# Expert pass: the gathered tokens are turned and scaled in two halves, in separate PSUM banks, with the up-projection reordered to start on the first half

A Trainium2 kernel in raw Bass, reviewed for correctness before it was run.

## The reference

~~~python
import jax, jax.numpy as jnp
from jax import lax
import numpy as np
D_MODEL = 1024
BATCH = 1
SEQ = 256
DEPTH = 2
CHUNK = 64
MIX_WIDTH = D_MODEL
A_HEADS = 4
A_DK = 128
A_DV = 128
B_HEADS = 4
B_DK = 64
B_DV = 128
GLA_RANK = 16
GLA_TAU = 16.0
C_HEADS = 4
C_DK = 64
C_DV = 128
ROPE_BASE = 10000.0
D_WIDTH = 512
D_BLOCKS = 8
D_BLOCK_DIM = D_WIDTH // D_BLOCKS
D_CONV = 4
RGLRU_C = 8.0
MOE_GROUPS = 4
MOE_EXPERTS_PER_GROUP = 8
MOE_N_EXPERTS = MOE_GROUPS * MOE_EXPERTS_PER_GROUP
MOE_TOPK = 2
MOE_DFF = 512
N_EVEN = (DEPTH + 1) // 2
N_ODD = DEPTH // 2
EPS = 1e-6
EVEN_SPLITS = (A_HEADS * A_DK, A_HEADS * A_DK, A_HEADS * A_DV, A_HEADS * A_DV,
               B_HEADS * B_DK, B_HEADS * B_DK, B_HEADS * B_DV, GLA_RANK, B_HEADS * B_DV)
EVEN_IN = sum(EVEN_SPLITS)
ODD_SPLITS = (C_HEADS * C_DK, C_HEADS * C_DK, C_HEADS * C_DV, C_HEADS * C_DV, D_WIDTH, D_WIDTH)
ODD_IN = sum(ODD_SPLITS)
kernel_name = 'hybrid_hgrn2_gla_retnet_rglru_hmoe'
def rms_norm(x, w):
    xf = x.astype(jnp.float32)
    y = xf * lax.rsqrt(jnp.mean(xf * xf, axis=-1, keepdims=True) + EPS)
    return (y * w.astype(jnp.float32)).astype(x.dtype)
def split_cols(t, sizes):
    return jnp.split(t, [int(c) for c in np.cumsum(sizes)[:-1]], axis=-1)
def split_heads(t, n_heads):
    B, L, _ = t.shape
    return t.reshape(B, L, n_heads, -1).transpose(0, 2, 1, 3)
def merge_heads(t):
    B, H, L, d = t.shape
    return t.transpose(0, 2, 1, 3).reshape(B, L, H * d)
def head_norm(o, w, center):
    if center:
        o = o - jnp.mean(o, axis=-1, keepdims=True)
    o = o * lax.rsqrt(jnp.mean(o * o, axis=-1, keepdims=True) + EPS)
    H, dv = o.shape[1], o.shape[3]
    return o * w.astype(jnp.float32).reshape(1, H, 1, dv)
def rope(t, pos):
    half = t.shape[-1] // 2
    inv = ROPE_BASE ** (-jnp.arange(half, dtype=jnp.float32) / half)
    ang = pos[:, None] * inv[None, :]
    cos, sin = jnp.cos(ang), jnp.sin(ang)
    t1, t2 = t[..., :half], t[..., half:]
    return jnp.concatenate([t1 * cos - t2 * sin, t1 * sin + t2 * cos], axis=-1)
def chunked_gla(q, k, v, log_g):
    B, H, L, dk = q.shape
    dv = v.shape[-1]
    n = L // CHUNK
    def to_chunks(t):
        return jnp.moveaxis(t.astype(jnp.float32).reshape(B, H, n, CHUNK, t.shape[-1]), 2, 0)
    causal = jnp.tril(jnp.ones((CHUNK, CHUNK), dtype=bool))[:, :, None]
    def step(S, blk):
        qc, kc, vc, gc = blk
        b = jnp.cumsum(gc, axis=2)
        b_last = b[:, :, -1:, :]
        o_inter = jnp.einsum('bhtd,bhdv->bhtv', qc * jnp.exp(b), S)
        rel = jnp.where(causal, b[:, :, :, None, :] - b[:, :, None, :, :], -jnp.inf)
        scores = jnp.einsum('bhtd,bhsd,bhtsd->bhts', qc, kc, jnp.exp(rel))
        o_intra = jnp.einsum('bhts,bhsv->bhtv', scores, vc)
        S = jnp.exp(b_last)[:, :, 0, :, None] * S + jnp.einsum(
            'bhsd,bhsv->bhdv', kc * jnp.exp(b_last - b), vc)
        return S, o_inter + o_intra
    S0 = jnp.zeros((B, H, dk, dv), jnp.float32)
    _, o = lax.scan(step, S0, (to_chunks(q), to_chunks(k), to_chunks(v), to_chunks(log_g)))
    return jnp.moveaxis(o, 0, 2).reshape(B, H, L, dv)
def even_mixer(h, w_in, lb, gla_w_up, gla_b_up, hgrn_norm_w, gla_norm_w, w_out):
    proj = (h @ w_in).astype(jnp.float32)
    a_q, a_f, a_i, a_g, b_q, b_k, b_v, b_low, b_r = split_cols(proj, EVEN_SPLITS)
    f = lb + (1.0 - lb) * jax.nn.sigmoid(a_f)
    o_a = chunked_gla(split_heads(a_q, A_HEADS), split_heads(1.0 - f, A_HEADS),
                      split_heads(a_i, A_HEADS), split_heads(jnp.log(f), A_HEADS))
    y_a = merge_heads(head_norm(o_a, hgrn_norm_w, False)) * jax.nn.silu(a_g)
    z = b_low @ gla_w_up + gla_b_up
    log_alpha = jax.nn.log_sigmoid(z) / GLA_TAU
    o_b = chunked_gla(split_heads(b_q * B_DK ** -0.5, B_HEADS), split_heads(b_k, B_HEADS),
                      split_heads(b_v, B_HEADS), split_heads(log_alpha, B_HEADS))
    y_b = merge_heads(head_norm(o_b, gla_norm_w, False)) * jax.nn.silu(b_r)
    y = jnp.concatenate([y_a, y_b], axis=-1).astype(h.dtype)
    return y @ w_out
def odd_mixer(h, w_in, ret_norm_w, conv_w, conv_b, w_r, b_r, w_i, b_i, lam, w_out):
    B, L, _ = h.shape
    proj = (h @ w_in).astype(jnp.float32)
    c_q, c_k, c_v, c_g, d_x, d_gate = split_cols(proj, ODD_SPLITS)
    pos = jnp.arange(L, dtype=jnp.float32)
    q = rope(split_heads(c_q, C_HEADS), pos)
    k = rope(split_heads(c_k, C_HEADS), pos) * C_DK ** -0.5
    log_gamma = jnp.log1p(-jnp.exp2(-5.0 - jnp.arange(C_HEADS, dtype=jnp.float32)))
    log_g = jnp.broadcast_to(log_gamma[None, :, None, None], (B, C_HEADS, L, C_DK))
    o_c = chunked_gla(q, k, split_heads(c_v, C_HEADS), log_g)
    y_c = merge_heads(head_norm(o_c, ret_norm_w, True)) * jax.nn.silu(c_g)
    xp = jnp.pad(d_x, ((0, 0), (D_CONV - 1, 0), (0, 0)))
    xc = conv_b
    for j in range(D_CONV):
        xc = xc + xp[:, j:j + L, :] * conv_w[j]
    xb = xc.reshape(B, L, D_BLOCKS, D_BLOCK_DIM)
    r = jax.nn.sigmoid(jnp.einsum('blnd,nde->blne', xb, w_r).reshape(B, L, D_WIDTH) + b_r)
    i = jax.nn.sigmoid(jnp.einsum('blnd,nde->blne', xb, w_i).reshape(B, L, D_WIDTH) + b_i)
    log_a = -RGLRU_C * r * jax.nn.softplus(-lam)
    a = jnp.exp(log_a)
    u = jnp.sqrt(-jnp.expm1(2.0 * log_a)) * (i * xc)
    def combine(left, right):
        a1, b1 = left
        a2, b2 = right
        return a1 * a2, a2 * b1 + b2
    _, hs = lax.associative_scan(combine, (a, u), axis=1)
    y_d = hs * jax.nn.gelu(d_gate)
    y = jnp.concatenate([y_c, y_d], axis=-1).astype(h.dtype)
    return y @ w_out
def hier_moe(h, w_group, b_group, w_expert, b_expert, w1, w3, w2):
    B, L, D = h.shape
    xt = h.reshape(B * L, D)
    g_logits = (xt @ w_group).astype(jnp.float32) + b_group
    g_prob = jax.nn.softmax(g_logits, axis=-1)
    g_idx = jnp.argmax(g_logits, axis=-1)
    g_w = jnp.take_along_axis(g_prob, g_idx[:, None], axis=-1)
    e_logits = ((xt @ w_expert).astype(jnp.float32) + b_expert).reshape(-1, MOE_GROUPS, MOE_EXPERTS_PER_GROUP)
    e_sel = jnp.take_along_axis(e_logits, g_idx[:, None, None], axis=1)[:, 0]
    top_v, top_i = lax.top_k(e_sel, MOE_TOPK)
    top_w = jax.nn.softmax(top_v, axis=-1)
    e_gate = jnp.sum(jax.nn.one_hot(top_i, MOE_EXPERTS_PER_GROUP) * top_w[..., None], axis=1)
    gate = (jax.nn.one_hot(g_idx, MOE_GROUPS)[:, :, None] * e_gate[:, None, :]
            * g_w[:, :, None]).reshape(-1, MOE_N_EXPERTS)
    def expert_step(acc, p):
        w1e, w3e, w2e, ge = p
        hid = jax.nn.silu(xt @ w1e) * (xt @ w3e)
        return acc + ge[:, None].astype(xt.dtype) * (hid @ w2e), None
    out, _ = lax.scan(expert_step, jnp.zeros_like(xt), (w1, w3, w2, gate.T))
    return out.reshape(B, L, D)
def setup_inputs(seed: int = 0) -> dict:
    key = jax.random.key(seed)
    ks = jax.random.split(key, 32)
    f32 = jnp.float32
    def nrm(k, shape, scale):
        return jax.random.normal(k, shape, f32) * scale
    def gain(k, shape):
        return 1.0 + 0.02 * jax.random.normal(k, shape, f32)
    u = jax.random.uniform(ks[18], (N_ODD, D_WIDTH), f32, minval=0.9, maxval=0.999)
    s = u ** (1.0 / RGLRU_C)
    return {
        'x': nrm(ks[0], (BATCH, SEQ, D_MODEL), 1.0),
        'norm_mix': gain(ks[1], (DEPTH, D_MODEL)),
        'norm_ffn': gain(ks[2], (DEPTH, D_MODEL)),
        'norm_final': gain(ks[3], (D_MODEL,)),
        'even_w_in': nrm(ks[4], (N_EVEN, D_MODEL, EVEN_IN), D_MODEL ** -0.5),
        'hgrn_lb_logits': nrm(ks[5], (DEPTH + 1, A_HEADS * A_DK), 0.5),
        'hgrn_norm_w': gain(ks[6], (N_EVEN, A_HEADS * A_DV)),
        'gla_w_up': nrm(ks[7], (N_EVEN, GLA_RANK, B_HEADS * B_DK), GLA_RANK ** -0.5),
        'gla_b_up': nrm(ks[8], (N_EVEN, B_HEADS * B_DK), 0.02),
        'gla_norm_w': gain(ks[9], (N_EVEN, B_HEADS * B_DV)),
        'even_w_out': nrm(ks[10], (N_EVEN, MIX_WIDTH, D_MODEL), MIX_WIDTH ** -0.5),
        'odd_w_in': nrm(ks[11], (N_ODD, D_MODEL, ODD_IN), D_MODEL ** -0.5),
        'ret_norm_w': gain(ks[12], (N_ODD, C_HEADS * C_DV)),
        'conv_w': nrm(ks[13], (N_ODD, D_CONV, D_WIDTH), D_CONV ** -0.5),
        'conv_b': nrm(ks[14], (N_ODD, D_WIDTH), 0.02),
        'rglru_w_r': nrm(ks[15], (N_ODD, D_BLOCKS, D_BLOCK_DIM, D_BLOCK_DIM), D_BLOCK_DIM ** -0.5),
        'rglru_b_r': nrm(ks[16], (N_ODD, D_WIDTH), 0.02),
        'rglru_w_i': nrm(ks[17], (N_ODD, D_BLOCKS, D_BLOCK_DIM, D_BLOCK_DIM), D_BLOCK_DIM ** -0.5),
        'rglru_b_i': nrm(ks[19], (N_ODD, D_WIDTH), 0.02),
        'rglru_lambda': jnp.log(s) - jnp.log1p(-s),
        'odd_w_out': nrm(ks[20], (N_ODD, MIX_WIDTH, D_MODEL), MIX_WIDTH ** -0.5),
        'moe_w_group': nrm(ks[21], (DEPTH, D_MODEL, MOE_GROUPS), D_MODEL ** -0.5),
        'moe_b_group': nrm(ks[22], (DEPTH, MOE_GROUPS), 0.01),
        'moe_w_expert': nrm(ks[23], (DEPTH, D_MODEL, MOE_N_EXPERTS), D_MODEL ** -0.5),
        'moe_b_expert': nrm(ks[24], (DEPTH, MOE_N_EXPERTS), 0.01),
        'moe_w1': nrm(ks[25], (DEPTH, MOE_N_EXPERTS, D_MODEL, MOE_DFF), D_MODEL ** -0.5),
        'moe_w3': nrm(ks[26], (DEPTH, MOE_N_EXPERTS, D_MODEL, MOE_DFF), D_MODEL ** -0.5),
        'moe_w2': nrm(ks[27], (DEPTH, MOE_N_EXPERTS, MOE_DFF, D_MODEL), MOE_DFF ** -0.5),
    }
def reference(x, norm_mix, norm_ffn, norm_final, even_w_in, hgrn_lb_logits, hgrn_norm_w,
              gla_w_up, gla_b_up, gla_norm_w, even_w_out, odd_w_in, ret_norm_w, conv_w, conv_b,
              rglru_w_r, rglru_b_r, rglru_w_i, rglru_b_i, rglru_lambda, odd_w_out,
              moe_w_group, moe_b_group, moe_w_expert, moe_b_expert, moe_w1, moe_w3, moe_w2):
    lb_table = jnp.cumsum(jax.nn.softmax(hgrn_lb_logits.astype(jnp.float32), axis=0), axis=0)
    for l in range(DEPTH):
        j = l // 2
        hn = rms_norm(x, norm_mix[l])
        if l % 2 == 0:
            mix = even_mixer(hn, even_w_in[j], lb_table[l], gla_w_up[j], gla_b_up[j],
                             hgrn_norm_w[j], gla_norm_w[j], even_w_out[j])
        else:
            mix = odd_mixer(hn, odd_w_in[j], ret_norm_w[j], conv_w[j], conv_b[j],
                            rglru_w_r[j], rglru_b_r[j], rglru_w_i[j], rglru_b_i[j],
                            rglru_lambda[j], odd_w_out[j])
        x = x + mix
        x = x + hier_moe(rms_norm(x, norm_ffn[l]), moe_w_group[l], moe_b_group[l],
                         moe_w_expert[l], moe_b_expert[l], moe_w1[l], moe_w3[l], moe_w2[l])
    return rms_norm(x, norm_final)
_drawn_inputs = setup_inputs
def setup_inputs(seed=0):
    import zlib
    import numpy as np
    out = dict(_drawn_inputs(seed))
    spreads = {}
    factors = {'norm_final': 9.001,
     'gla_b_up': 7.286,
     'ret_norm_w': 4.059,
     'rglru_b_r': 53.472,
     'rglru_b_i': 35.578,
     'moe_b_group': 2.748}
    for name, (base, spread) in spreads.items():
        noise = np.random.default_rng([zlib.crc32(name.encode()), seed]).standard_normal(out[name].shape)
        drawn = base * np.exp(spread * noise) if base else spread * noise
        out[name] = __import__('jax').numpy.asarray(drawn.astype(out[name].dtype))
    for name, factor in factors.items():
        out[name] = (out[name] * factor).astype(out[name].dtype)
    return out
~~~

## The kernel before

This version passed the check below.

Parts that the change does not touch are left out, as marked.

~~~python
from contextlib import ExitStack
import numpy as np
import concourse.bass as bass
from concourse import mybir
F32 = mybir.dt.float32
F32R = mybir.dt.float32r
I32 = mybir.dt.int32
U8 = mybir.dt.uint8
BF16 = mybir.dt.bfloat16
ACT = mybir.ActivationFunctionType
ALU = mybir.AluOpType
AX = mybir.AxisListType
P = 128
T = 256
TT = T // P
D = 1024
KC = D // P
EPS = 1e-6
HEADS = 4
CONV = 4
RG_C = 8.0
NG, NE_G = 4, 8
NE = NG * NE_G
ROUTE = NG + NE
FF = 512
PASS = 32
Q = P // PASS
SLOTS = 3
SLOT = 3 * D * FF // P
PIECE = KC * 512
ORDER = (2, 0, 1)
HALF = PIECE // 2
LOW_AT = 8192
LOW = 32
FOURTH = 3
LEVELS = (64, 32, 16, 8, 4, 2, 1)
GROUPS = ((0, 0), (1, 0), (0, 1), (1, 1))
OUT_BANKS = ((0, 2, 4, 5), (4, 5, 6, 7))
TURN_BANKS = (6, 7, 1, 3)
ROUTE_BANKS = ((0, 2, 4), (0, 1, 2))
X_BANK = 4
ROW_BANK = 7
LAG = 2
UNITS = ((1, 0), (1, PIECE), (1, 2 * PIECE), (0, 0))
STEPS = tuple([(n, u, h) for n, u in order for h in range(1 if n == "b_low" else 2)] for order in (
# ... lines 46 to 48 left out
SPLIT = ("a_f", "a_q", "d_x", "even_out1", "odd_out0")
def last_step(l, name):
    return max(i for i, step in enumerate(STEPS[l], 1) if step[0] == name)
BIG1, FILLER, TAKEN = 1.0e30, 3.0e38, -3.0e38
FILLERS = 6
EVEN_COLS = {"a_q": 0, "a_f": 512, "a_i": 1024, "a_g": 1536, "b_qk": 2048, "b_v": 2560, "b_low": 3072, "b_r": 3088}
ODD_COLS = {"c_qk": 0, "c_v": 512, "c_g": 1024, "d_x": 1536, "d_gate": 2048}
SHAPE_CONSTS = {"ident": 128, "ones": 128, "row_of": 128, "col_of": KC, "before": 128, "iota": 256, "down4": 4,
                "swap": 128, "rope": 1024, "decay": 1536}
KEPT = {"ident": 128, "ones": 128, "before": 128, "iota": 256, "down4": 4}
LENT = {"swap": 128, "rope": 1024, "decay": 1536, "w_rg": 1024, "row_of": 128, "col_of": KC}
VECTORS = {"norm_mix": 16, "norm_ffn": 16, "norm_route": 16, "lb": 12, "even_w": 8, "gla_b": 2, "ret_w": 4, "conv_w": 16,
# ... lines 61 to 67 left out
def shape_constants():
# ... lines 69 to 78 left out
    for parity in range(2):
        for block in range(3):
            for pair in range(2):
                gap = p[None, :] - p[:, None] + (P if block == 2 else 0)
                decay[:, parity, block, pair] = np.where(gap >= 0, np.exp(np.maximum(gap, 0) * log_gamma[2 * pair + parity]), 0)
    parts = {"ident": np.eye(P), "row_of": (p[:, None] % (P // KC) == p[None, :] // KC),
             "col_of": (p[:, None] // (P // KC) == np.arange(KC)[None, :]), "before": (p[:, None] < p[None, :]), "ones": np.ones((P, P)),
             "swap": (p[:, None] == (p[None, :] ^ half)), "rope": rope, "decay": decay.reshape(P, -1),
             "iota": np.broadcast_to(np.arange(1, T + 1), (P, T)),
             "down4": np.broadcast_to(np.arange(NG, 0, -1), (P, NG))}
    packed = np.concatenate([np.asarray(parts[n], np.float32) for n in SHAPE_CONSTS], axis=1)
    masks = np.stack([(p[:, None] // (2 * h) == p[None, :] // (2 * h)) & (p[:, None] % (2 * h) < h) & (p[None, :] % (2 * h) >= h)
                      for h in LEVELS], axis=1)
    return np.ascontiguousarray(packed), np.ascontiguousarray(masks.astype(np.float32).reshape(P, -1))
class Staged:
    def __init__(self, sem, each):
        self.sem, self.each = sem, each
    def at(self, stage, value):
        return self.sem, self.each * stage + value
def trunk(nc, x_in, even_w_in, even_w_out, odd_w_in, odd_w_out, gla_w_up, rglru_w_r, rglru_w_i,
          moe_w1, moe_w3, moe_w2, norm_final, vectors, shape_consts, masks_in, out):
    const_at, _ = places(SHAPE_CONSTS)
    kept_at, n_kept = places(KEPT)
    lent_at, n_lent = places(LENT)
    assert n_lent <= PIECE
    vec_at, n_vec = places(VECTORS)
    with ExitStack() as ctx:
        def sb(name, shape, dt=F32):
            return ctx.enter_context(nc.sbuf_tensor(name, shape, dt))
        def sem(name):
            return ctx.enter_context(nc.semaphore(name))
        low_banks = ctx.enter_context(nc.psum_tensor("low_banks", [P, Q, 512], F32))
        sums_of_x = ctx.enter_context(nc.psum_tensor("sums_of_x", [P, Q, 512], F32))
        bank = [low_banks[:, q, :] for q in range(Q)] + [sums_of_x[:, q, :] for q in range(Q)]
        def x_half(h):
            return sums_of_x[:, 2 * h:2 * h + 2, :].rearrange("p q (a t) -> p a q t", a=TT)
        def chunk_in_bank(k):
            return bank[X_BANK + k // 2][:, k % 2 * T:k % 2 * T + T]
        weights_at = -(-nc.sbuf_base // 32) * 32
        weights = sb("weights", [P, SLOTS, SLOT])
        x_at = -(-nc.sbuf_base // 32) * 32
        x = sb("x", [P, TT, D])
        act_at = -(-nc.sbuf_base // 32) * 32
        act_T = sb("act_T", [P, KC, T])
        assert act_at - x_at == 4 * HALF
        y_at = -(-nc.sbuf_base // 32) * 32
        y_T = sb("y_T", [P, KC, T])
        consts = sb("consts", [P, n_kept])
        vecs = sb("vecs", [P, n_vec])
        masks = sb("masks", [P, len(LEVELS) * P], U8)
        tok = sb("tok", [P, TT, D])
        gates = sb("gates", [P, TT, D])
        sums = sb("sums", [P, 2])
        root = sb("root", [P, 2])
        scale = sb("scale", [P, 2])
        scale_2 = sb("scale_2", [P, 2])
        lb_e = sb("lb_e", [P, 3, 4])
        lb_t = sb("lb_t", [P, 3, 4])
        head_ss = sb("head_ss", [P, 16])
        head_r = sb("head_r", [P, 16])
        head_m = sb("head_m", [P, 8])
        lent_from = -(-nc.sbuf_base // 32) * 32
        lent = sb("lent", [P, PIECE])
        w_rg = lent[:, lent_at["w_rg"][0]:lent_at["w_rg"][0] + 1024].rearrange("p (g m c) -> p g m c", g=2, m=4)
        sp = sb("sp", [P, 8, 4])
        counts = sb("counts", [1, NE], I32)
        zeros = sb("zeros", [P, T], BF16)
        spare = sb("spare", [P, 4])
        w_cols = sb("w_cols", [P, 2 * KC])
        def const(name, a=0, b=None):
            at, w = (kept_at if name in KEPT else lent_at)[name]
            return (consts if name in KEPT else lent)[:, at + a:at + (w if b is None else b)]
        up_pairs = nc.alloc_sbuf_tensor_at("up_pairs", [P, (lent_from - weights_at) // 4 + PIECE], F32, offset=weights_at)
# ... lines 152 to 167 left out
        def vec(name, a=0, b=None):
            at, w = vec_at[name]
            return vecs[:, at + a:at + (w if b is None else b)]
        ident = const("ident")
        rests = {unit: nc.alloc_sbuf_tensor_at(f"w_lo{unit}", [P, PIECE], F32R, offset=weights_at + 4 * (UNITS[unit][0] * SLOT + UNITS[unit][1]))
                 for unit in range(len(UNITS))}
# ... lines 174 to 185 left out
        SA = work(8192, 1536)
        SB = work(9728, 1536)
# ... lines 188 to 200 left out
        DXW = T + 4
        dx = work(7168, 4 * DXW).rearrange("p (m t) -> p m t", m=4)
        o1 = 7168 + 4 * DXW
        SC = work(o1, 1536)
# ... lines 205 to 227 left out
        logits_T = kept[:, 1, 0:T]
        pick = over("gates", TT, PASS)
        spread = over("gates", TT, P)
        place = over("gates", TT, NE)
# ... lines 232 to 240 left out
        spread_T = over("gates", TT * P)
        got = over("gates", T)
        got_T = over("gates", 2, Q, PASS)
        silu = over("gates", P)
        hid = over("gates", P)
        hid_T = over("gates", Q, PASS)
        y_tok = over("gates", T)
        ident_loaded, vecs_loaded, route_w_loaded, w_up_loaded = map(sem, ("ident_loaded", "vecs_loaded", "route_w_loaded", "w_up_loaded"))
# ... lines 249 to 333 left out
        got_kept = sem("got_kept")
        got_turned = sem("got_turned")
        got_scaled = sem("got_scaled")
        spread_turned = sem("spread_turned")
        spread_kept = sem("spread_kept")
# ... lines 339 to 363 left out
        def over_experts(eng, l, expert, counts_ready, apart=FOURTH + 1, late=False):
# ... lines 365 to 369 left out
            def run(e, like, turn, tokens, read_tokens):
                def passes(body):
                    with eng.Fori(0, tokens, PASS) as base:
                        body(base, eng.snap(n, min_val=0, max_val=2 * NE * T // PASS), read_tokens)
                        eng.reg_add(n, n, 1)
                expert(e, like, turn, passes)
# ... lines 376 to 390 left out
            one(NE - 1, NE - 1, 0)
            return eng.snap(n, min_val=0, max_val=2 * NE * T // PASS)
        block = ctx.enter_context(nc.Block())
        @block.sync
        def _(sp_q):
            def x_tile(a):
                sp_q.dma_start(x[:, a, :], x_in[0, a * P:(a + 1) * P, :]).then_inc(x_loaded[a], 16)
            def piece(name, unit, w_in, cols, width=512):
# ... lines 399 to 401 left out
                if unit == 0 and name in SPLIT:
                    for half, (first, last) in enumerate(((0, 2), (2, 4), (4, KC))):
                        sp_q.dma_start(dst[:, first:last, :], src[:, first:last, :]).then_inc(half_loaded[name, half][0], 16)
                elif name in SPLIT:
# ... lines 406 to 423 left out
            def up_to(e):
                tokens = sp_q.value_load(counts[0:1, bass.ds(e, 1)], min_val=0, max_val=T)
                with sp_q.Fori(0, tokens, PASS):
                    sp_q.reg_add(passes, passes, 1)
                return sp_q.snap(passes, min_val=1, max_val=2 * NE * T // PASS)
            def load_w(l, e, src, place, loaded):
                sp_q.dma_start(at_place(place), src[l, bass.ds(e, 1)].rearrange("o (p k) f -> p (o k f)", k=KC)
# ... lines 431 to 480 left out
            def load_experts(l):
# ... lines 482 to 501 left out
                if l:
                    sp_q.dma_start(final_w, norm_final.rearrange("(o d) -> o d", o=1).to_broadcast([P, D])).then_inc(final_w_loaded, 16)
                with sp_q.Fori(0, (NE - 2 - 2 * FOURTH) // 3) as i:
                    for j in range(3):
# ... lines 506 to 526 left out
            C = EVEN_COLS
# ... lines 528 to 573 left out
            C = ODD_COLS
# ... lines 575 to 630 left out
        def _(pe):
# ... lines 632 to 697 left out
            def turn_y(l, first, at_bank):
                for b in range(2):
                    for j in range(2):
                        k = first + 2 * b + j
                        for a in range(TT):
                            at = j * T + a * P
                            ins = pe.transpose(bank[at_bank + b][:, at:at + P], gates[:, a, k * P:(k + 1) * P], ident)
                    ins.then_inc(y_turned.sem, 1)
            def norms_of_tokens(s, b):
# ... lines 707 to 726 left out
            def finish_out(l, i):
# ... lines 728 to 731 left out
                def turn(t, js=range(4)):
                    a, h = GROUPS[t]
                    pe.wait_ge(*x_added.at(l, 2 * h + 2))
                    for j in js:
                        k = 4 * h + j
                        if l == 0:
                            ins = pe.transpose(bank[TURN_BANKS[t]][:, j * P:(j + 1) * P], act_T[:, k, a * P:(a + 1) * P], ident)
                        else:
                            at = a * T + k % 2 * P
                            ins = pe.matmul(bank[X_BANK + k // 2][:, at:at + P], act_T[:, k, a * P:(a + 1) * P], ident,
                                            start=(a == 0 and k % 2 == 0), stop=True, skip_group_check=True)
                    if js[-1] == 3:
# ... lines 744 to 765 left out
                for a in range(TT):
                    for c in range(2):
                        ins = pe.matmul(turned_logits[:, a * 64:a * 64 + ROUTE], logits_T[:, a * P:(a + 1) * P],
                                        ident[:, 64 * c:64 * c + ROUTE], start=(c == 0), stop=(c == 1))
                ins.then_inc(logits_turned.sem, 1)
                if l == 1:
# ... lines 772 to 780 left out
            def even_mixer():
# ... lines 782 to 871 left out
                def heads(grp):
                    for a in range(TT):
                        for h in range(HEADS):
                            blocks = [(0, 0)] if a == 0 else [(2, 0), (1, 1)]
                            for j, (b, src) in enumerate(blocks):
                                S = SAv[:, b, h, :] if grp == 0 else SBv[:, h % 2, b, h // 2, :]
# ... lines 878 to 903 left out
            def odd_mixer():
# ... lines 905 to 940 left out
                pe.wait_ge(rotated, 1)
                for b, (s0, t0) in enumerate(((0, 0), (P, P), (0, P))):
                    for m in range(2):
                        for parity in range(2):
# ... lines 945 to 957 left out
                for a in range(TT):
                    for h in range(HEADS):
                        blocks = [(0, 0)] if a == 0 else [(2, 0), (1, 1)]
                        for j, (b, src) in enumerate(blocks):
                            ins = pe.matmul(bank[2 + a][:, h * P:(h + 1) * P], SCv[:, h % 2, b, h // 2, :],
                                            tok[:, src, h * P:(h + 1) * P], start=(j == 0), stop=(j == len(blocks) - 1))
# ... lines 964 to 975 left out
            def route(l):
                def begin_sums(b):
                    for k in (2 * (b - X_BANK), 2 * (b - X_BANK) + 1):
                        ins = pe.matmul(chunk_in_bank(k), ident, act_T[:, k, :], start=(k % 2 == 0), stop=True, skip_group_check=True)
                    return ins
                if l == 0:
# ... lines 982 to 984 left out
                pe.wait_ge(*chosen_set.at(l, 1))
                pe.wait_ge(consts_loaded, 16)
                pe.matmul(bank[0][:, 0:NE], const("before"), chosen[:, 0, :], start=True, stop=True)
                pe.matmul(bank[0][:, NE:2 * NE], const("before"), chosen[:, 1, :], start=True, stop=False)
                pe.matmul(bank[0][:, NE:2 * NE], const("ones"), chosen[:, 0, :], start=False, stop=True)
                pe.matmul(bank[0][:, 64:64 + NE], const("ones"), chosen[:, 0, :], start=True, stop=False)
                pe.matmul(bank[0][:, 64:64 + NE], const("ones"), chosen[:, 1, :], start=False, stop=True).then_inc(ranks_ready.sem, 1)
                if l == 0:
                    pe.wait_ge(*x_kept.at(0, 2))
                    begin_sums(6)
                    begin_sums(7).then_inc(sums_begun, 1)
            def experts(l):
                def start():
                    if l == 1:
                        pe.wait_ge(*mean_set.at(3, 1))
                        keep_warm(4, 2)
                    pe.wait_ge(*x_kept.at(l, 4))
                    pe.wait_ge(*routed.at(l, 2))
                def expert(e, like, turn, passes):
                    last, slot = like == NE - 1, ORDER[like % 3]
                    up = up_view(like)
                    down = weights[:, slot, 2 * PIECE:].rearrange("p (c d) -> p c d", c=Q)
                    all_up, all_down = up_count(l, like) + 32 * turn, down_count(l, like) + 16 * turn
                    def body(base, n, read_tokens):
                        pe.wait_ge(picked, 2 * n + 2)
                        for a in range(TT):
                            for q in range(Q):
                                ins = pe.matmul(bank[0][PASS * q:PASS * (q + 1), 0:T], pick[:, a, :], kept[:, a, q * T:(q + 1) * T],
                                                start=(a == 0), stop=(a == TT - 1), tile_position=(0, PASS * q), skip_group_check=True)
                        ins.then_inc(gathered, 1)
                        pe.wait_ge(spread_set, 2 * n + 2)
                        for a in range(TT):
                            ins = pe.transpose(bank[3][:, T + a * P:T + (a + 1) * P], spread[:, a, :], ident)
                        ins.then_inc(spread_turned, 1)
                        pe.wait_ge(got_kept, n + 1)
                        for s in range(2):
                            ins = pe.transpose(bank[1][:, s * P:(s + 1) * P], got[:, s * P:(s + 1) * P], ident)
                        ins.then_inc(got_turned, 1)
                        pe.wait_ge(got_scaled, n + 1)
                        if last:
                            keep_warm(8, 0)
                            pe.wait_ge(*up_begun.at(l, 32))
                        elif like == FOURTH:
                            pe.wait_ge(*fourth_up.at(l, 64))
                        else:
                            pe.wait_ge(up_loaded[up_slot(like)], all_up)
                        for k in range(KC):
                            if last and k == KC // 2:
                                pe.wait_ge(up_loaded[up_slot(like)], all_up)
                            for j in range(Q):
                                ins = pe.matmul(bank[2][PASS * j:PASS * (j + 1), 0:T], got_T[:, k % 2, k // 2, :],
                                                up[:, k, :, j * P:(j + 1) * P], start=(k == 0), stop=(k == KC - 1),
                                                tile_position=(0, PASS * j), skip_group_check=True)
                            if k == KC // 2 - 1:
                                ins.then_inc(up_half_done, 1)
                        ins.then_inc(up_done, 1)
                        read_tokens()
                        pe.wait_ge(spread_kept, n + 1)
                        pe.wait_ge(hid_turned, n + 1)
                        if last:
                            pe.wait_ge(*down_begun.at(l, 16))
                        else:
                            pe.wait_ge(down_loaded[slot], all_down)
                        for c in range(Q):
                            rows_of_c = fourth_down[:, c, :] if like == FOURTH and c < TT else down[:, c, :]
                            if last and c == Q // 2:
                                pe.wait_ge(down_loaded[slot], all_down)
                            for q in range(Q):
                                ins = pe.matmul(bank[3][PASS * q:PASS * (q + 1), T:2 * T], hid_T[:, c, :],
                                                rows_of_c[:, q * T:(q + 1) * T], start=(c == 0), stop=(c == Q - 1),
                                                tile_position=(0, PASS * q), skip_group_check=True)
                        ins.then_inc(down_done, 1)
                        pe.wait_ge(y_kept, n + 1)
                        for j in range(TT):
                            for q in range(Q):
                                rows = slice(PASS * q, PASS * (q + 1))
                                dst, part = bank[X_BANK + q][:, j * T:(j + 1) * T], slice(j * P, (j + 1) * P)
                                if l == 0:
                                    ins = pe.matmul(dst, y_tok[rows, part], spread_T[rows, :], start=False, stop=True,
                                                    tile_position=(PASS * q, 0), skip_group_check=True)
                                else:
                                    ins = pe.matmul(dst, spread_T[rows, part], y_tok[rows, :], start=False, stop=True,
                                                    tile_position=(PASS * q, 0), skip_group_check=True)
                        ins.then_inc(scattered, 1)
                    passes(body)
                over_experts(pe, l, expert, start, late=True)
            pe.wait_ge(pool_set, 2)
            keep_warm(10, 0)
            pe.wait_ge(ident_loaded, 32)
            turn_tokens()
# ... lines 1075 to 1082 left out
        def _(act):
# ... lines 1084 to 1144 left out
            def even_mixer():
# ... lines 1146 to 1211 left out
                root_heads(0)
                for j, (dst, src) in enumerate(((SB[:, 512:768], bank[6][:, 0:256]), (SB[:, 1280:1536], bank[7][:, 0:256]))):
                    act.wait_ge(scores_ready_B, 2 * (len(LEVELS) + 1) + j + 1)
                    act.copy(dst, src).then_inc(cross_kept_B, 1)
# ... lines 1216 to 1227 left out
            def odd_mixer():
# ... lines 1229 to 1241 left out
                for pair in range(2):
                    for g, (dst, name) in enumerate(((rr, "b_r"), (ii, "b_i"))):
                        act.wait_ge(rg_ready, 2 * pair + g + 1)
                        for j in range(2):
# ... lines 1246 to 1257 left out
                act.wait_ge(*step_done.at(1, 6))
                for m, b in enumerate((6, 7, 0, 1)):
                    act.copy(dg[:, m * T:(m + 1) * T], bank[b][:, 0:T]).then_inc(dg_kept, 1)
                round_step(1, 8)
# ... lines 1262 to 1290 left out
            def experts(l):
                def expert(e, like, turn, passes):
                    def body(base, n, read_tokens):
                        act.wait_ge(gathered, n + 1)
                        act.copy(got[:, :], bank[0][:, 0:T]).then_inc(got_kept, 1)
                        act.wait_ge(spread_turned, n + 1)
                        act.copy(spread_T[:, :], bank[3][:, T:2 * T]).then_inc(spread_kept, 1)
# ... lines 1298 to 1358 left out
        def _(dve):
# ... lines 1360 to 1373 left out
            def pair_hi(l, b):
                if l == 0:
                    dve.wait_ge(turned, b + 1)
                w = w_cols[:, KC * l + 2 * b:KC * l + 2 * b + 2]
                tt(pair_of(act_hi, b), pair_in_bank(X_BANK + b), w.unsqueeze(2).to_broadcast([P, 2, T]), ALU.mult).then_inc(scaled_v.sem, 1)
            def chunk_lo(l, k):
                dve.wait_ge(*(scaled_a.at(l, k // 2 * 2 - 2) if k >= 4 else scaled_v.at(l, k // 2 + 1)))
# ... lines 1381 to 1409 left out
            def token_scale(l):
# ... lines 1411 to 1413 left out
                for a in range(TT):
                    ts(sumsq[:, a * P:(a + 1) * P], ident, scale[:, a:a + 1], None, ALU.mult).then_inc(row_scaled.sem, 1)
            def add_squares(s, b):
                dve.wait_ge(*squared.at(s, b + 1))
# ... lines 1418 to 1423 left out
            def y_scale(l, b, at_bank, w):
                dve.wait_ge(*y_turned.at(l, b + 1))
                tt(y_hi[:, 2 * b:2 * b + 2, :], bank[at_bank][:, :].rearrange("p (k t) -> p k t", k=2),
                   w[:, 2 * b:2 * b + 2].unsqueeze(2).to_broadcast([P, 2, T]), ALU.mult).then_inc(y_scaled_v.sem, 1)
                dve.wait_ge(*y_scaled_v.at(l, b // 2 + 1))
                for k in range(2 * b, 2 * b + 4):
# ... lines 1430 to 1463 left out
            def lower_bound():
                lb = vec("lb").rearrange("p (r h) -> p r h", r=3)
                link(dve.tensor_reduce(lb_e[:, 0, :], lb.rearrange("p r h -> p h r"), AX.X, ALU.max))
                tt(lb_t[:, :, :], lb, lb_e[:, 0:1, :].to_broadcast([P, 3, 4]), ALU.subtract).then_inc(lb_set, 1)
                dve.wait_ge(lb_exped, 1)
                link(dve.tensor_reduce(lb_t[:, 2, :], lb_e[:, :, :].rearrange("p r h -> p h r"), AX.X, ALU.add))
# ... lines 1470 to 1491 left out
            def even_mixer():
# ... lines 1493 to 1495 left out
                dve.wait_ge(*step_done.at(0, 2))
                tt(kA.rearrange("p (m t) -> p m t", m=4), low_banks[:, :, 0:T], row.unsqueeze(1).to_broadcast([P, 4, T]),
                   ALU.mult).then_inc(af_kept, 1)
                rest_step(0, 4)
# ... lines 1500 to 1509 left out
                def gap(i, buf, b_run, read, count, ready):
# ... lines 1511 to 1516 left out
                    if h == P:
                        ins = tt(v[:, :, 0:h], border.to_broadcast([P, n, h]), bv[:, :, 0:h], ALU.subtract)
                    else:
                        ins = tt(v, bv, border.to_broadcast([P, n, 2 * h]), ALU.subtract)
                    ins.then_inc(ready, 1)
                def decay(i, buf, k_, q_, exped, done):
# ... lines 1523 to 1537 left out
                def keep(i, dst, src, kept):
                    if i == 0:
                        tt(dst.rearrange("p (n t) -> p n t", t=P), src[:, 0:512].rearrange("p (n t) -> p n t", t=P),
                           ident.unsqueeze(1).to_broadcast([P, 4, P]), ALU.mult).then_inc(kept, 1)
                        return
                    h = LEVELS[i - 1]
                    nb, n = P // (2 * h), dst.shape[1] // P
                    mask = maskv[:, i - 1, :].rearrange("p (b c) -> p b c", c=2 * h)[:, :, h:]
                    dve.copy_predicated(dst.rearrange("p (n b c) -> p n b c", n=n, c=2 * h)[:, :, :, h:],
                                        mask.unsqueeze(1).to_broadcast([P, n, nb, h]),
                                        src[:, 0:n * 64].rearrange("p (n b c) -> p n b c", n=n, c=h)).then_inc(kept, 1)
                def keep_A(i):
# ... lines 1550 to 1567 left out
                tt(qA.rearrange("p (m t) -> p m t", m=4), qA.rearrange("p (m t) -> p m t", m=4),
                   row.unsqueeze(1).to_broadcast([P, 4, T]), ALU.mult).then_inc(aq_scaled, 1)
                dve.wait_ge(*step_done.at(0, 5))
                tt(low, bank[0][:, 0:T], row, ALU.mult).then_inc(low_kept, 1)
# ... lines 1572 to 1582 left out
                for v in (qB, kB):
                    v = v.rearrange("p (m t) -> p m t", m=2)
                    tt(v, v, row.unsqueeze(1).to_broadcast([P, 2, T]), ALU.mult).then_inc(bqk_scaled, 1)
                decay_A(2)
                dve.wait_ge(z_logged, 1)
# ... lines 1588 to 1647 left out
            def odd_mixer():
# ... lines 1649 to 1660 left out
                for pair in range(2):
                    both = slice(2 * pair, 2 * pair + 2)
                    link(tt(dx[:, both, 3:3 + T], dx[:, both, 3:3 + T], row.unsqueeze(1).to_broadcast([P, 2, T]), ALU.mult))
                    for j in range(CONV):
                        for n in range(2):
# ... lines 1666 to 1682 left out
                tmpv, rawv, rotv = (z.rearrange("p (z m t) -> p z m t", z=2, m=2) for z in (tmp, raw, rot))
                mark(tt(tmpv, rawv, tables[:, 0].unsqueeze(2).to_broadcast([P, 2, 2, T]), ALU.mult))
                rest_step(1, 6)
                dve.wait_ge(swapped, 2)
                for z in range(2):
                    mark(tt(rotv[:, z], bank[4 + z][:, :].rearrange("p (m t) -> p m t", m=2),
                            tables[:, 1, z:z + 1].to_broadcast([P, 2, T]), ALU.mult))
                dve.wait_ge(vector_step, steps[0])
                tt(rot, rot, tmp, ALU.add).then_inc(rotated, 1)
# ... lines 1692 to 1703 left out
                dgm = dg.rearrange("p (m t) -> p m t", m=4)
                tt(dgm, dgm, row.unsqueeze(1).to_broadcast([P, 4, T]), ALU.mult).then_inc(dg_scaled, 1)
                rest_step(1, 8)
                decay = const("decay").rearrange("p (q c) -> p q c", q=2)
                SCq = SC.rearrange("p (q c) -> p q c", q=2)
                for j, (q, a, b, bk) in enumerate(((0, 0, 512, 2), (1, 0, 512, 3), (0, 512, 768, 4), (1, 512, 768, 5))):
                    dve.wait_ge(ret_ready, j + 1)
                    tt(SCq[:, q, a:b], bank[bk][:, 0:b - a], decay[:, q, a:b], ALU.mult).then_inc(ret_kept, 1)
# ... lines 1712 to 1723 left out
                for a in range(TT):
# ... lines 1725 to 1729 left out
                    stt(gates[:, a, 512:1024].rearrange("p (h c) -> p h c", h=HEADS), hv, scale[:, a:a + 1],
                        mean.unsqueeze(2).to_broadcast([P, HEADS, P]), ALU.mult, ALU.subtract).then_inc(centred, 1)
                rest_step(1, 11)
                for a in range(TT):
# ... lines 1734 to 1751 left out
            def route(l):
# ... lines 1753 to 1770 left out
                link(dve.tensor_reduce(top_mark, marks, AX.X, ALU.max))
                link(tt(others, marks, top_mark.to_broadcast([P, TT, NG]), ALU.not_equal))
                for a in range(TT):
                    v = lm[:, a].rearrange("p (g e) -> p g e", g=NG)
                    mark(stt(v, others[:, a].unsqueeze(2).to_broadcast([P, NG, NE_G]), -BIG1, v, ALU.mult, ALU.add))
                dve.wait_ge(vector_step, steps[0])
                for a in range(TT):
                    mark(dve.max(r_tops[:, a, :], lm[:, a, :]))
                tt(gap, g, top_g.to_broadcast([P, TT, NG]), ALU.subtract).then_inc(group_gap.sem, 1)
                dve.wait_ge(vector_step, steps[0])
                link(dve.tensor_copy(r_pair[:, :, 0:2], r_tops[:, :, 0:2]))
                for a in range(TT):
                    mark(dve.match_replace(r_left[:, a, :], r_pair[:, a, :], row[:, a, :], TAKEN))
                tt(below, lm, r_tops[:, :, 0:1].to_broadcast([P, TT, NE]), ALU.subtract).then_inc(top_gap.sem, 1)
                dve.wait_ge(vector_step, steps[0])
                tt(chosen[:, :, :], r_left[:, :, 0:NE], lm, ALU.not_equal).then_inc(chosen_set.sem, 1)
                dve.wait_ge(*group_exped.at(l, 1))
                mark(dve.tensor_reduce(sum_g, e4, AX.X, ALU.add))
                dve.wait_ge(*top_exped.at(l, 1))
                dve.wait_ge(*chosen_set.at(l, 1))
                link(tt(below, e32, chosen[:, :, :], ALU.mult))
                link(dve.tensor_reduce(total, below, AX.X, ALU.add))
                link(tt(total, total, sum_g, ALU.mult))
                link(dve.reciprocal(total, total))
                link(tt(gate[:, :, :], below, total.to_broadcast([P, TT, NE]), ALU.mult))
                dve.wait_ge(*ranks_ready.at(l, 1))
                dve.tensor_copy(counts[0:1, :], bank[0][0:1, 64:64 + NE]).then_inc(routed.sem, 1)
                stt(place[:, :, :], bank[0][:, 0:2 * NE].rearrange("p (a e) -> p a e", a=TT), 1.0, chosen[:, :, :],
                    ALU.add, ALU.mult).then_inc(routed.sem, 1)
            def experts(l, w):
                def expert(e, like, turn, passes):
                    def body(base, n, read_tokens):
                        numbers = const("iota")[:, bass.ds(base.with_bounds(max_val=T - PASS), PASS)]
                        for a in range(TT):
                            ts(pick[:, a, :], numbers, place[:, a, bass.ds(e, 1)], scale[:, a:a + 1],
                               ALU.is_equal, ALU.mult).then_inc(picked, 1)
                        for a in range(TT):
                            ts(spread[:, a, :].rearrange("p (q s) -> p q s", q=Q), numbers.unsqueeze(1).to_broadcast([P, Q, PASS]),
                               place[:, a, bass.ds(e, 1)], gate[:, a, bass.ds(e, 1)], ALU.is_equal, ALU.mult).then_inc(spread_set, 1)
                        read_tokens()
                        dve.wait_ge(got_turned, n + 1)
                        tt(got_T[:, :, :, :], bank[1][:, 0:T].rearrange("p (s q t) -> p s q t", s=2, q=Q),
                           w.rearrange("p (q s) -> p s q", s=2).unsqueeze(3).to_broadcast([P, 2, Q, PASS]),
                           ALU.mult).then_inc(got_scaled, 1)
                        dve.wait_ge(silu_done, n + 1)
                        tt(hid[:, :], silu[:, :], bank[2][:, P:2 * P], ALU.mult).then_inc(hid_ready, 1)
                        dve.wait_ge(hid_ready, n + 1)
                        dve.transpose(hid_T[:, :, :], hid[:, :].rearrange("p (f c) -> p c f", c=Q)).then_inc(hid_turned, 1)
                    passes(body)
                total = over_experts(dve, l, expert, lambda: dve.wait_ge(*routed.at(l, 2)), late=True)
                dve.wait_ge(scattered, total)
            norm_columns()
            split_first(0)
            rest_step(0, 3)
            softplus_start()
            lower_bound()
            even_mixer()
            route(0)
            experts(0, vec("norm_ffn", 0, 8))
            dve.wait_ge(*fourth_up.at(0, 64))
            dve.wait_ge(*down_begun.at(0, 16))
            dve.wait_ge(down_loaded[ORDER[(NE - 1) % 3]], down_count(0, NE - 1))
            split_first(1)
            odd_mixer()
            route(1)
            experts(1, vec("norm_ffn", 8, 16))
            dve.wait_ge(*fourth_up.at(1, 64))
            dve.wait_ge(final_w_loaded, 16)
            for h in (1, 0):
                if h == 0:
                    dve.wait_ge(*squared.at(4, 2))
                tt(x[:, :, h * 512:(h + 1) * 512].rearrange("p a (q t) -> p a q t", q=2), x_half(h),
                   final_w[:, h * 512:(h + 1) * 512].rearrange("p (q t) -> p q t", q=2).unsqueeze(1).to_broadcast([P, TT, 2, T]),
                   ALU.mult).then_inc(weighed, 1)
            dve.wait_ge(*squared.at(4, 4))
            stt(sums[:, :], head_ss[:, 0:2], EPS, head_ss[:, 2:4], ALU.add, ALU.add).then_inc(mean_set.sem, 1)
            dve.wait_ge(*rooted.at(4, 1))
            dve.reciprocal(scale[:, :], root[:, :]).then_inc(final_scale, 1)
            dve.wait_ge(final_scale, 1)
            dve.wait_ge(weighed, 2)
            ts(tok[:, 1, :], x[:, 1, :], scale[:, 1:2], None, ALU.mult).then_inc(final_set_v, 1)
def kernel(**inputs):
# ... lines 1853 to 1883 left out
    for name, v in feeds.items():
        arrays[f"in_{name}_dram"] = v
        args.append(nc.dram_tensor(f"in_{name}_dram", v.shape, mybir.dt.from_np(v.dtype), kind="ExternalInput").ap())
    args.append(nc.dram_tensor("out_dram", (1, T, D), F32, kind="ExternalOutput").ap())
# ... lines 1888 to 1891 left out
~~~

## The change

Each expert pass transposes the gathered tokens on TensorE, scales them by the norm weights on VectorE, and feeds them to the up-projection. The change pipelines this hand-over. Each 128-column half gets its own PSUM bank and its own semaphore count, so VectorE can scale half 0 while TensorE turns half 1. The up-projection visits chunks in the order 0, 2, 1, 3, 4, 6, 5, 7, so its first two chunks need only half 0 and it can start one VectorE instruction earlier.

~~~diff
--- before.py
+++ after.py
@@ -111,8 +111,10 @@
         sums_of_x = ctx.enter_context(nc.psum_tensor("sums_of_x", [P, Q, 512], F32))
         bank = [low_banks[:, q, :] for q in range(Q)] + [sums_of_x[:, q, :] for q in range(Q)]
         def x_half(h):
             return sums_of_x[:, 2 * h:2 * h + 2, :].rearrange("p q (a t) -> p a q t", a=TT)
+        def got_bank(s):
+            return bank[1][:, 0:P] if s == 0 else bank[0][:, T:T + P]
         def chunk_in_bank(k):
             return bank[X_BANK + k // 2][:, k % 2 * T:k % 2 * T + T]
         weights_at = -(-nc.sbuf_base // 32) * 32
         weights = sb("weights", [P, SLOTS, SLOT])
@@ -1017,26 +1019,27 @@
                             ins = pe.transpose(bank[3][:, T + a * P:T + (a + 1) * P], spread[:, a, :], ident)
                         ins.then_inc(spread_turned, 1)
                         pe.wait_ge(got_kept, n + 1)
                         for s in range(2):
-                            ins = pe.transpose(bank[1][:, s * P:(s + 1) * P], got[:, s * P:(s + 1) * P], ident)
-                        ins.then_inc(got_turned, 1)
-                        pe.wait_ge(got_scaled, n + 1)
+                            pe.transpose(got_bank(s), got[:, s * P:(s + 1) * P], ident).then_inc(got_turned, 1)
+                        pe.wait_ge(got_scaled, 2 * n + 1)
                         if last:
                             keep_warm(8, 0)
                             pe.wait_ge(*up_begun.at(l, 32))
                         elif like == FOURTH:
                             pe.wait_ge(*fourth_up.at(l, 64))
                         else:
                             pe.wait_ge(up_loaded[up_slot(like)], all_up)
-                        for k in range(KC):
+                        for step, k in enumerate((0, 2, 1, 3, 4, 6, 5, 7)):
+                            if step == 2:
+                                pe.wait_ge(got_scaled, 2 * n + 2)
                             if last and k == KC // 2:
                                 pe.wait_ge(up_loaded[up_slot(like)], all_up)
                             for j in range(Q):
                                 ins = pe.matmul(bank[2][PASS * j:PASS * (j + 1), 0:T], got_T[:, k % 2, k // 2, :],
                                                 up[:, k, :, j * P:(j + 1) * P], start=(k == 0), stop=(k == KC - 1),
                                                 tile_position=(0, PASS * j), skip_group_check=True)
-                            if k == KC // 2 - 1:
+                            if step == KC // 2 - 1:
                                 ins.then_inc(up_half_done, 1)
                         ins.then_inc(up_done, 1)
                         read_tokens()
                         pe.wait_ge(spread_kept, n + 1)
@@ -1807,12 +1810,13 @@
                         for a in range(TT):
                             ts(spread[:, a, :].rearrange("p (q s) -> p q s", q=Q), numbers.unsqueeze(1).to_broadcast([P, Q, PASS]),
                                place[:, a, bass.ds(e, 1)], gate[:, a, bass.ds(e, 1)], ALU.is_equal, ALU.mult).then_inc(spread_set, 1)
                         read_tokens()
-                        dve.wait_ge(got_turned, n + 1)
-                        tt(got_T[:, :, :, :], bank[1][:, 0:T].rearrange("p (s q t) -> p s q t", s=2, q=Q),
-                           w.rearrange("p (q s) -> p s q", s=2).unsqueeze(3).to_broadcast([P, 2, Q, PASS]),
-                           ALU.mult).then_inc(got_scaled, 1)
+                        for s in range(2):
+                            dve.wait_ge(got_turned, 2 * n + s + 1)
+                            tt(got_T[:, s, :, :], got_bank(s).rearrange("p (q t) -> p q t", q=Q),
+                               w.rearrange("p (q s) -> p s q", s=2)[:, s, :].unsqueeze(2).to_broadcast([P, Q, PASS]),
+                               ALU.mult).then_inc(got_scaled, 1)
                         dve.wait_ge(silu_done, n + 1)
                         tt(hid[:, :], silu[:, :], bank[2][:, P:2 * P], ALU.mult).then_inc(hid_ready, 1)
                         dve.wait_ge(hid_ready, n + 1)
                         dve.transpose(hid_T[:, :, :], hid[:, :].rearrange("p (f c) -> p c f", c=Q)).then_inc(hid_turned, 1)
~~~

## The check

The check is the build for the chip, then a run in the instruction-level simulator with its race detector on. The run must end, and the outputs must be finite and agree with the reference within bounds. The ways it can end:

A. it passes
B. a data race: two accesses to the same memory (SBUF, PSUM or DRAM) that nothing orders, a PSUM bank conflict among them
C. a semaphore race: a wait that different increments can meet, or an increment or clear that is not ordered with a wait and can change what the wait sees
D. deadlock or hang: instructions wait on each other for ever, whether the build finds the cycle, the simulator stops, or the run times out
E. NaN or inf turns up in an output or on the way
F. wrong values: finite, but they differ from the reference by more than the check allows
G. a read of memory that was never written or still holds another tile's data, or an access out of bounds
H. the build refuses the kernel: no space, an operand or instruction that the hardware rules do not allow, or a check of the builder such as low-precision accumulation
I. the chip stops the program with an error

## The review, before the run

**Counts.** `got_turned` rises twice per pass, once per transpose, and VectorE waits for `2 * n + s + 1`. `got_scaled` rises twice, and TensorE waits for `2 * n + 1` and then `2 * n + 2`. Both semaphores have one producer, and `n` runs on across experts and layers. The counts match with no deadlock: both transposes are issued before TensorE waits for any scaling.

**Up-projection order.** `got_T[:, k % 2, k // 2, :]` needs half 0 for even k. Steps 0 and 1 use k = 0 and 2, and the second wait stands before k = 1. `start` falls on the first step and `stop` on the last. The first four steps cover k = 0..3, so `up_half_done` still means the first half of the weights has been read. For the last expert, k = 4 comes at step 4, behind its `up_loaded` wait. All safe.

**Shapes.** `got_bank(s)` gives [P, 4, 32]. The weight view `[:, s, :]` is [P, 4], broadcast over 32. Chunk k = 2q + s keeps its meaning. Safe.

**`got_T` reuse.** VectorE writes pass n+1 only after a `got_turned` increment that follows pass n's up matmuls in TensorE order. Safe.

**Bank 1.** Only half 0 lands there. Its next write is a pass later, after TensorE has waited for `2 * n + 2`. Safe.

**Bank 0, start of a pass.** The gather writes columns 0:256, ScalarE copies them to `got`, and TensorE waits for `got_kept` before the half-1 transpose writes columns 256:384. The gather's accumulation is closed, so the transpose can disturb no partial sum. The next gather follows the `2 * n + 2` wait. Safe for ordinary experts.

**Bank 0, last expert.** This place deserves the least trust. After the first wait the code reads:

`pe.wait_ge(got_scaled, 2 * n + 1)`
`if last:`
`keep_warm(8, 0)`

The body of `keep_warm` is not shown, but its arguments look like a matmul count and a bank. Layer 1's start uses `keep_warm(4, 2)` while VectorE may still be reading the ranks in bank 0. The first call, `keep_warm(10, 0)`, comes when bank 0 is idle.

In the old version bank 0 was free at this point. ScalarE had copied it, both halves sat in bank 1, and `got_scaled` meant that all VectorE reads were over. Now count `2 * n + 1` says only that the bank 1 read is over. VectorE's next instruction reads `bank[0][:, T:T + P]`, and its `got_turned` wait is probably already met. The count `2 * n + 1` releases TensorE's writes to bank 0 while VectorE goes on to that read. The `2 * n + 2` wait stands later, inside the k loop, and orders nothing before `keep_warm`.

If the warm-up output is 256 columns wide, as the [P, T] `zeros` tile suggests, the bytes at 0:256 and 256:384 do not overlap. That does not help. The Trainium skill's PSUM page says two engines on one bank and 32-partition quadrant collide even at disjoint columns, and that the hardware does not arbitrate. Both accesses appear to cover all quadrants. A wider output would also overwrite half 1 before it is scaled.

The path is always built through `one(NE - 1, NE - 1, 0)`. It runs at least if expert 31 has a token. With 512 assignments over 32 experts, about 16 each, that is nearly certain.

Moving `keep_warm` behind the `2 * n + 2` wait, or giving it a bank nobody is reading, would close the hole.

**Numerics.** Only the summation order of eight chunks changes, which is negligible. No new memory is read unwritten.

**Remaining doubt.** `keep_warm`'s second argument may not be a bank, or the detector may look only at overlapping bytes. A hidden waiter on the old counts is unlikely.

Chances: A 18%, B 72%, C 2%, D 2%, E 1%, F 2%, G 1%, H 2%, I 0%.
Forecast: B.

## The result

The version failed with a data race.

~~~text
PsumBankConflict: PSUM bank conflict (core 0): PE WRITE(low_banks) and the earlier DVE READ(low_banks) both use PSUM bank 0, partitions 0-31, and nothing orders them: the earlier instruction is DVE instruction #491 and engine PE is only synchronized with DVE instructions through #490. Two engines may not access one 2048-byte PSUM bank within the same 32-partition quadrant at the same time, reads included and whether or not their bytes overlap (here partitions 0-127 on DVE and 0-127 on PE): the bank is one single-ported RAM per partition and the hardware does not arbitrate. On trn2 the NEFF runs to completion and NRT reports TRAINIUM_NC_ERROR_TYPE_PSUM_COLLISION (NRT_EXEC_COMPLETED_WITH_ERR, code 1004), a colliding read can return corrupted data and a colliding Activation or DVE write is mostly dropped; measured for every pairing of a PE write, an Activation read or write and a DVE read or write in one block, clean across quadrants and across banks. Order the two with a semaphore wait, or put them on different banks. (neuron-cc's scheduler fences such pairs, in a pass concourse does not run; Tile serializes the accesses to each PSUM bank.)
Prior Instruction I-6270 : DVE TensorTensor wait:S[got_turned]>=R[DVE_tmp_6267] out=[dt.float32@gates_set+1088:[[2048, 128], [1, 128]]] in=[dt.float32@low_banks_set+256:[[2048, 128], [1, 128]], dt.float32@vecs_set+17:[[754, 128], [2, 4], [0, 32]]] op=AluOpType.mult  update:S[got_scaled]++1
Current Instruction I-2694 :  PE Matmult wait:S[got_scaled]>=R[PE_tmp_2691] out=[dt.float32@low_banks_set:[[2048, 128], [1, 256]]] in=[dt.bfloat16@zeros_set:[[256, 128], [1, 256]], dt.bfloat16@zeros_set:[[256, 128], [1, 128]]] start_tensor_calc=True stop_tensor_calc=True tile_size=(128, 128) tile_position=(0, 0) 
~~~

## The repair

A later version passed the same check. Against the failing version:

~~~diff
--- before.py
+++ after.py
@@ -1017,19 +1017,19 @@
                         pe.wait_ge(spread_set, 2 * n + 2)
                         for a in range(TT):
                             ins = pe.transpose(bank[3][:, T + a * P:T + (a + 1) * P], spread[:, a, :], ident)
                         ins.then_inc(spread_turned, 1)
                         pe.wait_ge(got_kept, n + 1)
                         for s in range(2):
                             pe.transpose(got_bank(s), got[:, s * P:(s + 1) * P], ident).then_inc(got_turned, 1)
                         pe.wait_ge(got_scaled, 2 * n + 1)
                         if last:
-                            keep_warm(8, 0)
+                            keep_warm(8, 1)
                             pe.wait_ge(*up_begun.at(l, 32))
                         elif like == FOURTH:
                             pe.wait_ge(*fourth_up.at(l, 64))
                         else:
                             pe.wait_ge(up_loaded[up_slot(like)], all_up)
                         for step, k in enumerate((0, 2, 1, 3, 4, 6, 5, 7)):
                             if step == 2:
                                 pe.wait_ge(got_scaled, 2 * n + 2)
                             if last and k == KC // 2:
~~~

## Why

**The fault.** The change puts the second transposed half in bank 0: `bank[1][:, 0:P] if s == 0 else bank[0][:, T:T + P]`. It also weakens TensorE's first wait to `pe.wait_ge(got_scaled, 2 * n + 1)`. Directly behind that wait, and ahead of `pe.wait_ge(got_scaled, 2 * n + 2)`, stands an unchanged line for the last expert: `keep_warm(8, 0)`. That call writes bank 0.

**Before the change.** Both halves lay in bank 1. One VectorE instruction read them, and TensorE waited for its increment with `got_scaled` at `n + 1`. The gathered tokens in bank 0 had already been copied out by ScalarE, as `got_kept` showed. Bank 0 therefore had no reader left when the warm-up matmuls began.

**After the change, in one pass of the last expert:**

1. TensorE transposes half 0 into bank 1 and half 1 into bank 0. Each transpose raises `got_turned`.
2. VectorE scales half 0 out of bank 1, and `got_scaled` becomes `2 * n + 1`.
3. VectorE's next instruction waits for `got_turned` at `2 * n + 2` and reads `bank[0][:, T:T + P]`.
4. TensorE, released by step 2, writes bank 0 in `keep_warm`. Nothing makes it wait for step 3.

**The message fits this step by step.** The prior instruction is a VectorE multiply that waits on `got_turned`, reads `low_banks_set+256` for 128 columns and updates `got_scaled`. Offset 256 is column T of bank 0, so this is half 1. Its weight operand has step 2 and an odd start, `vecs_set+17`, as `[:, s, :]` gives for s = 1.

The current instruction is a matmul of `zeros_set` into `low_banks_set`, 256 columns wide, carrying the `got_scaled` wait. The text "engine PE is only synchronized with DVE instructions through #490" puts TensorE's knowledge one instruction short of #491. That agrees with #490 being the scaling of half 0. The columns 0:256 and 256:384 do not overlap. The checker objects to the shared bank and 32-partition quadrant.

**Other experts.** They do not reach the call. Behind `2 * n + 1` they run only steps 0 and 1 of the up-projection, which write bank 2 and read half 0 of `got_T`. The `2 * n + 2` wait stands before step 2, so also before the next gather into bank 0.

**The repair.** One line changes: `keep_warm(8, 0)` becomes `keep_warm(8, 1)`. Count `2 * n + 1` means exactly that VectorE has finished reading bank 1. Half 1 is no longer in that bank, so the warm-up may overwrite it. The next pass's transpose into bank 1 is issued by TensorE too, in program order after the warm-up. The wait now protects the bank that is written, so the line cures the fault and does not merely silence the check. The split counts, the reordered up-projection and the half-width multiplies stay as they were, and the later version passed with them.

Another cure would be to keep bank 0 and put the warm-up behind a wait for `2 * n + 2`. That would hold the warm-up until both halves are scaled (not run).

**What is not settled.** The message does not say in which layer or pass it arose. The weight offset suggests the first layer, but the code that places the vectors is not printed. The body of `keep_warm` is not printed either. That its second argument is a bank number is inferred from the message, where argument 0 writes bank 0, and from the repair, which passed with argument 1.

## On a chip

Yes, it could do harm. The Trainium skill's PSUM page reports that a TensorE write and a VectorE read on one bank and quadrant raise `PSUM_COLLISION` even at disjoint columns, with status 1004 and mostly wrong data in the read, which here could corrupt half 1 of `got_T`. Whether the two overlap in time in this kernel was not run on a chip, though the same increment releases the write while VectorE goes on to the read.

## The review in hindsight

The review named the lines, the engines and the bank, and forecast the right letter. The deciding step was to ask what the weaker count still proves: "Now count `2 * n + 1` says only that the bank 1 read is over." It applied this to `keep_warm(8, 0)`, which stands between that wait and the `2 * n + 2` wait and which the change leaves untouched.

It also did not take disjoint columns as an excuse. It estimated a 256-column output from the width of `zeros`, which the tool showed for the one matmul it reported, and applied the rule of bank and quadrant. With the body of `keep_warm` unseen, it marked the second argument as likely a bank and kept a share for passing. One of its two cures, a bank that nobody is reading, is the form the repair took. The message bears out the deciding step of the argument.

## What to carry to other kernels

When one wait is split into two counts, list every instruction between the first and the second wait, unchanged helper calls included, and check that each needs only what the first count proves. When data moves to another PSUM bank, look for every other user of that bank, dummy warm-up matmuls too. Judge PSUM conflicts by bank and 32-partition quadrant, because disjoint columns of one bank do not separate two engines.
